# A change to a kernel

A Trainium2 kernel in raw Bass. Each change is traced through the code before it is run; then its result is given, and at the end why.

## The inputs

From the reference program:

~~~python
D_MODEL = 1024
BATCH = 1
SEQ = 256
DEPTH = 1
GRID_W = 64
CTX_LEN = 256
M_HEADS = 8
M_QK_DIM = 64
M_V_DIM = 128
M_QK = M_HEADS * M_QK_DIM
M_V = M_HEADS * M_V_DIM
M_CHUNK = 64
H_HEADS = 8
H_K_DIM = 128
H_V_DIM = 128
H_K = H_HEADS * H_K_DIM
H_V = H_HEADS * H_V_DIM
H_CHUNK = 16
FFN_HIDDEN = 2816
N_MOD = 9
EPS = 1e-6
PROJ_SIZES = (M_QK, M_QK, M_V, M_V, 2 * M_HEADS, 2 * M_HEADS,
              H_K, 2 * H_K, H_V, H_V, D_MODEL, D_MODEL)
DEPTH_2 = 2
D_FF = 2816
NSA_HEADS = 8
NSA_GROUPS = 2
NSA_HPG = NSA_HEADS // NSA_GROUPS
NSA_DH = 64
CMP_BLOCK = 32
CMP_STRIDE = 16
CMP_HIDDEN = 256
SEL_BLOCK = 64
SEL_TOPN = 16
WINDOW = 512
Q_BLOCK = 64
GLA_HEADS = 4
GLA_DK = 128
GLA_DV = 256
GLA_RANK = 16
GLA_TAU = 16.0
GLA_CHUNK = 64
REL_BUCKETS = 32
REL_MAX_DIST = 1024
NEG = -1e30
D_IN = sum(W_IN_SPLITS)
_drawn_inputs = setup_inputs
def setup_inputs(seed=0):
    out = dict(first_inputs(seed))
    for name, value in second_inputs(seed + 1).items():
        if name != "x":
            out[name + "_2"] = value
    return out
def setup_inputs(seed=0):
    import zlib
    import numpy as np
    out = dict(_drawn_inputs(seed))
    spreads = {}
    factors = {'mlstm_norm': 4.247,
     'hgrn_lb_logits': 5.844,
     'hgrn_norm': 2.743,
     'cmp_pos_k_2': 4.309,
     'gla_a_b_2': 2.905,
     'ffn2_norm': 3.015}
    for name, (base, spread) in spreads.items():
        noise = np.random.default_rng([zlib.crc32(name.encode()), seed]).standard_normal(out[name].shape)
        drawn = base * np.exp(spread * noise) if base else spread * noise
        out[name] = jnp.asarray(drawn.astype(out[name].dtype))
    for name, factor in factors.items():
        out[name] = (out[name] * factor).astype(out[name].dtype)
    return out
~~~

## The kernel

This version passes the check below. Parts that the changes do not touch are left out, as marked.

~~~python
import math
import numpy as np
import concourse.bass as bass
from concourse import mybir
from contextlib import ExitStack
F32 = mybir.dt.float32
F32R = mybir.dt.float32r
I32 = mybir.dt.int32
ALU = mybir.AluOpType
ACT = mybir.ActivationFunctionType
AX = mybir.AxisListType
P = 128
D = 1024
KD = D // P
S = 256
ST = S // P
F = 2816
FT = F // P
N = 512
CW = 4
FIRST = 16512
SLOTS = 4
# ... lines 23 to 28 left out
def build(nc, t, out):
    ctx = ExitStack()
    with ctx:
# ... lines 32 to 39 left out
        AT_XT = FIRST + 4 * SLOTS * CW * N
        AT_ARENA = AT_XT + 4 * KD * 2 * S
        def parts(name, at, *shape):
            return nc.alloc_sbuf_tensor_at(name, [P, *shape], F32R, offset=at)
# ... lines 44 to 70 left out
        gT = room(0, FT, 2 * S)
# ... lines 72 to 76 left out
        sum_c = [room(FT * 2 * S, 2, N), room(25600, 2, N)]
        xTl = room(13312, KD, 2 * S)
        xTl_r = parts("xT_low_parts", AT_ARENA + 4 * 13312, KD, 2 * S)
        high = parts("ring_high", AT_ARENA + 4 * 17408, SLOTS, CW * N)
# ... lines 81 to 86 stand in the diff
        cross = room(3072, 2, 2, S)
        both = room(4096, 2, 2, S)
# ... lines 89 to 99 left out
        Hm = room(10240, ST, D)
# ... lines 101 to 106 left out
        hTm_high, hTm_low = (parts(name, AT_ARENA + 4 * at, KD, S) for name, at in (("hTm_high", 17408), ("hTm_low", 19456)))
        hTx_high, hTx_low = (parts(name, AT_ARENA + 4 * at, KD, S) for name, at in (("hTx_high", 10240), ("hTx_low", 13312)))
        yTm_high, yTm_low = (parts(name, AT_ARENA + 4 * at, KD, S) for name, at in (("yTm_high", 6144), ("yTm_low", 8192)))
        part = room(4096, 4, N)
# ... lines 111 to 117 left out
        qh = room(12288, 4, S)
        QP = [room(10240 + 1024 * d, 4, S) for d in range(2)]
        KX = [room(13312 + 2048 * d, 2, 4, S) for d in range(2)]
# ... lines 121 to 130 left out
        rows = xn[:, :, :].rearrange("p a b -> p (a b)")
# ... lines 132 to 201 left out
        r2 = room(7168, ST, D)
        hT_high, hT_low = (parts(name, AT_ARENA + 4 * at, KD, S) for name, at in (("hT_high", 20080), ("hT_low", 22128)))
# ... lines 204 to 222 left out
        pair = [ctx.enter_context(nc.psum_tensor(f"pair{i}", [P, 2, N], F32)) for i in range(4)]
        bank = [pair[i // 2][:, i % 2, :] for i in range(8)]
        acc, trb, misc = bank[0:4], bank[4:6], bank[6:8]
        side = bank[2:4]
# ... lines 227 to 232 left out
        read = [sem(f"chunk_read{i}") for i in range(SLOTS)]
# ... lines 234 to 244 left out
        prod4_done = sem("wide_hidden")
        gh4_done = sem("wide_hidden_high")
# ... lines 247 to 253 left out
        evac = [sem(f"evacuated{i}") for i in range(4)]
        tr_full = sem("transposed")
        tr_out = sem("transposed_out")
# ... lines 257 to 289 left out
        hm_half = sem("matrix_memory_normed")
# ... lines 291 to 319 left out
        side_out = [sem(f"side_products_out{i}") for i in range(2)]
# ... lines 321 to 330 left out
        gm1_sig = sem("second_merge_gate_sigmoid")
# ... lines 332 to 354 left out
        dg_full = sem("diagonal_products")
        kx_done = sem("recurrence_keys")
# ... lines 357 to 366 left out
        class Count:
            def __init__(self):
                self.block = 0
                self.f = self.fstep = self.dn = self.full = self.turn = 0
                self.chunk = self.acc = self.tr = self.bc = self.resid = self.squares = self.sd = self.rstd = self.turned = self.split = self.seq = 0
                self.hn = self.y = self.d = self.e = self.g = self.a = self.p = 0
                self.raw = self.scaled = 0
# ... lines 374 to 380 stand in the diff
                return m
            return FIRST_MIX + layer * (MIX - len(PLAIN)) + sum(i not in PLAIN for i in range(m))
# ... lines 383 to 438 left out
        def _(pe):
            c = Count()
            owed = []
            def mm(o, l, r, start, stop, inc=None):
                m = pe.matmul(o, l, r, start=start, stop=stop)
                if inc is not None:
                    m.then_inc(inc, 1)
                elif owed:
                    m.then_inc(owed.pop(), 1)
            def chunk_wait(n, i=None, per=0):
                pe.wait_ge(loaded[n % SLOTS], up(16 * (n // SLOTS + 1), i, 16 * per))
# ... lines 450 to 554 left out
            def ffn(nt, raw=None, raw_next=False, double=False, bias=False):
# ... lines 556 to 598 left out
                def up_steps(j, f, steps):
                    for half, ks in steps:
                        if f == 0 and half == 0 and raw is None:
                            pe.wait_ge(x_split, c.split - (KD - max(ks.stop, 2) if nt == 4 else 2 - ks.start // 2))
                        o = pair[f % 2][:, half, :]
                        for k in ks:
                            wl, wh = weights(j, 2 * k + half, P)
                            last = half == 1 and k == KD - 1
# ... lines 607 to 618 left out
                def down_tile(j, i):
# ... lines 620 to 626 left out
                    pe.wait_ge(gl4_done if nt == 4 else g_done, c.f + fs[last_chunk] + 1)
# ... lines 628 to 634 stand in the diff
                            pe.wait_ge(prod4_done, c.f + FT)
                        wl, wh = weights(j, 2 * (f % 2) + n, N)
# ... lines 637 to 661 left out
            def down(nt, kt, src):
                for n in range(2):
                    for k in range(kt):
                        q = n * kt + k
                        ch = c.chunk + q // CW
                        if q % CW == 0:
                            chunk_wait(ch)
# ... lines 669 to 712 left out
            def flips(src, u, ready=None, value=None):
                if ready is not None:
                    pe.wait_ge(ready, value)
                for t_ in range(2):
                    if c.tr >= 4:
                        pe.wait_ge(tr_out, c.tr - 3)
                    for j in range(4):
                        m = pe.transpose(turn[c.tr % 4][:, j * P:(j + 1) * P],
                                         src[:, t_, (4 * u + j) * P:(4 * u + j + 1) * P], ident[:, :])
                    m.then_inc(tr_full, 1)
                    c.tr += 1
            def mlstm():
# ... lines 725 to 756 left out
                def values(h):
                    if h >= 1:
                        pe.wait_ge(h_done, h)
                    for d in range(2):
                        pe.wait_ge(pm_done, 2 * h + d + 1)
                        for tt in range(2):
                            keys = [n for n in range(4) if n >= 2 or (n <= tt if d == 0 else n >= tt)]
                            for n in keys:
                                m = pe.matmul(misc[d][:, tt * 129:(tt + 1) * 129],
# ... lines 766 to 788 stand in the diff
                    for i in range(4):
                        g, t_ = divmod(i, 2)
                        n, ts_ = c.acc + i, slice(t_ * P, (t_ + 1) * P)
                        if (part_, i) in between:
                            between[part_, i]()
                        if part_ == 0:
                            bank_wait(n)
                        if i == 0:
                            pe.wait_ge(tr_out, turned - 2 + 2 * part_)
                        for k in range(CW):
                            wl, wh = mix_weights(CW * (2 * part_ + g) + k, slice(0, N), t_ == 0)
                            k_, last = CW * part_ + k, part_ == 1 and k == CW - 1
                            whole = src[0][part_] if type(src[0]) is list else src[0]
                            mm3(acc[n % 4], whole[:, k_, ts_], src[1][:, k_, ts_], wl, wh, k_ == 0, last,
                                acc_full if last else None)
                        if t_:
                            owed.append(read[(c.chunk + 2 * part_ + g) % SLOTS])
                        if raw_next and part_ and i:
                            turn_raw("quad", i - 1, c.acc)
                c.acc += 4
                c.chunk += 4
                c.mix += 4
# ... lines 811 to 840 left out
            def level(hg, l, d):
# ... lines 842 to 845 left out
                if B < 64:
                    if 7 * hg + l:
                        pe.wait_ge(lv_p[d], 7 * hg + l)
                    for i in range(8):
                        st, hh = divmod(i, 4)
                        for half in range(2):
                            ks = slice(st * P + 64 * half, st * P + 64 * half + 64)
                            mm(b[64 * half:64 * half + 64, 64 * i:64 * i + 64], K[:, hh, ks], Q[:, hh, ks],
                               True, True, lv_a[d] if i == 7 and half else None)
                elif B == 64:
                    if hg:
                        pe.wait_ge(half_out, hg)
                    for i in range(8):
                        st, hh = divmod(i, 4)
# ... lines 860 to 862 left out
                else:
                    pe.wait_ge(lv_p[d], 7 * hg + 6)
                    for hh in range(4):
# ... lines 866 to 881 stand in the diff
                    pe.wait_ge(lv_g[d], 9 * hg + 9)
                for hh in range(4):
                    bank_wait(c.acc)
                    for st in range(2):
                        for d in range(2):
                            m = pe.matmul(acc[c.acc % 4][:, st * S:(st + 1) * S],
                                          KX[d][:, 1, hh, st * P:(st + 1) * P], QP[d][:, hh, :],
                                          start=d == 0, stop=d == 1)
                    m.then_inc(acc_full, 1)
# ... lines 891 to 903 stand in the diff
                            mm(acc[c.acc % 4][:, hh * P:(hh + 1) * P], src, vi[:, n, hh * P:(hh + 1) * P],
                               n == 0, n == 3, acc_full if n == 3 and hh == 3 else None)
                    c.acc += 1
            def hgrn():
                pe.wait_ge(permuted, 1)
                def beside(hg, l):
# ... lines 910 to 939 left out
            def bias_toeplitz():
                pe.wait_ge(bias_dma, 32)
                pe.matmul(bank[7][0:H, 0:RW], table, onehot, start=True, stop=True).then_inc(bias_rows, 1)
            def side_wait():
# ... lines 944 to 951 stand in the diff
                return ring_r[:, slot].rearrange("p a b -> p (a b)")[:, at], mix_high(len(mix_chunk) - 2, m)[:, at]
            def group_done():
                owed.append(read[(c.chunk + 1) % SLOTS])
                c.chunk += 2
                c.mix += 2
            def pre_bank():
                if c.pre >= 8:
                    pe.wait_ge(pre_out[c.pre % 8], c.pre // 8)
                c.pre += 1
                return bank[pre_of(c.pre - 1)]
            def pre_settled(banks):
                for n in range(c.pre - 8, c.pre):
# ... lines 964 to 970 stand in the diff
                for part in range(2):
                    if turned is not None:
# ... lines 973 to 979 stand in the diff
                               pre_full if k == KD - 1 else None)
                        if first and part == 0 and b is fs[0][0]:
                            first()
                    for b, ts_ in ts:
                        for k in range(CW * part, CW * part + CW):
                            wl, wh = mix_weights(k, slice(0, width), True)
                            mm3(b[:, 0:width], whole[:, k, ts_], rest[:, k, ts_], wl, wh, k == 0, k == KD - 1,
                                pre_full if k == KD - 1 else None)
                    if part == 0:
                        owed.append(read[c.chunk % SLOTS])
# ... lines 990 to 1001 stand in the diff
                        ts_ = slice(t_ * P, (t_ + 1) * P)
                        for k in range(CW * part, CW * part + CW):
                            wl, wh = mix_weights(k, slice(0, N), n == 0)
                            inc = None
                            if k == KD - 1:
                                inc = side_full
                            elif last and n and k == CW - 1:
                                inc = read[c.chunk % SLOTS]
                            mm3(b, src[0][:, k, ts_], src[1][:, k, ts_], wl, wh, k == 0, k == KD - 1, inc)
# ... lines 1011 to 1028 stand in the diff
                for ht in range(2):
                    mm(b[:, 32 * ht:32 * ht + 32], cmp_part[:, x, ht * P:(ht + 1) * P], sel, True, True,
# ... lines 1031 to 1110 left out
                def values(j):
                    if c.ns + j:
                        pe.wait_ge(ns_h, c.ns + j)
                    pe.wait_ge(ns_pa, 2 * (c.ns + j) + 2)
                    pe.wait_ge(ns_pb, 2 * (c.ns + j) + 2)
                    b = out_bank
                    for kind in range(2):
                        for g, f in enumerate(halves):
                            pe.matmul(b[f, 0:S], vsw[:, 0, kind * P + 64 * g:kind * P + 64 * g + 64],
                                      PT[:, g, kind * 384:kind * 384 + S], start=kind == 0, stop=False)
                    for g, f in enumerate(halves):
                        pe.matmul(b[f, 0:S], vcmp[:, g, :], PT[0:15, g, 768:1024], start=False, stop=False)
                    for kind in range(2):
                        for g, f in enumerate(halves):
                            m = pe.matmul(b[f, P:S], vsw[:, 1, kind * P + 64 * g:kind * P + 64 * g + 64],
                                          PT[:, g, kind * 384 + S:kind * 384 + 384], start=False, stop=kind == 1)
                    m.then_inc(ns_o, 1)
# ... lines 1128 to 1150 left out
            def layer():
                ffn(2, raw=("down", c.resid - 4), raw_next=True, double=not c.layer)
                mix_chunk.append(c.chunk)
                c.mix = 0
                c.split += 4
                c.layer += 1
# ... lines 1157 to 1169 stand in the diff
                pre_group((0,), (0, 1), 16, 280, 280)
                m = c.pre - 3
# ... lines 1172 to 1179 left out
                for n in range(4):
# ... lines 1181 to 1186 left out
                    for k in range(CW):
                        wl, wh = mix_weights(CW * g + k, slice(0, N), t_ == 0)
                        mm3(b, oaT_high[:, k, ts_], oaT_low(k)[:, ts_], wl, wh, k == 0, k == CW - 1,
                            side_full if k == CW - 1 else None)
                    c.side += 1
                    if t_:
# ... lines 1193 to 1200 stand in the diff
                    for n in (c.side - 2, c.side - 1):
                        pe.wait_ge(side_out[n % 2], n // 2 + 1)
                assert c.acc % 4 == 0
# ... lines 1204 to 1217 left out
        def _(act):
# ... lines 1219 to 1337 left out
            def split(b, j):
                ch = block_chunk[b] + j
                act.wait_ge(loaded[ch % SLOTS], 16 * (ch // SLOTS + 1))
                act.activation(high[:, ch % SLOTS, :],
                               ring[:, ch % SLOTS].rearrange("p a b -> p (a b)"), ACT.Copy).then_inc(high_ready, 1)
            def mix_split(l, m):
                ch = mix_chunk[l + 1] + m
                act.wait_ge(loaded[ch % SLOTS], 16 * (ch // SLOTS + 1))
                if l < 0 and m >= 3:
                    if m in (24, 25):
                        act.wait_ge(permuted, 1)
                    before = mix_chunk[0] + (m - 3 if m < 24 else 19 if m < 26 else m - 2 if m < 46 else max(43, m - 4))
                    act.wait_ge(read[before % SLOTS], before // SLOTS + 1)
                for half in (slice(0, 2 * N), slice(2 * N, 4 * N)):
                    act.activation(mix_high(l, m)[:, half], ring[:, ch % SLOTS].rearrange("p a b -> p (a b)")[:, half],
                                   ACT.Copy).then_inc(mix_high_ready, 1)
            def flips_high(dst, u, grid=False):
                for t_ in range(2):
                    act.wait_ge(tr_full, c.tr + 1)
                    o, src = turned_pair(dst, u, t_, turn[c.tr % 4], grid)
                    act.activation(o, src, ACT.Copy).then_inc(tr_high, 1)
                    c.tr += 1
            def ffn(nt, then_ffn=False, then_mix=None, raw=False, double=False):
                def root_take():
                    c.raw += 1
                    act.wait_ge(root_full, c.raw)
# ... lines 1364 to 1372 stand in the diff
                        act.wait_ge(prod4_done, f - 1)
                    act.activation(sil4[:, f % 2, :], pair[f % 2][:, 0, :], ACT.Silu).then_inc(sil4_done, 1)
                def cross_copy(f):
# ... lines 1376 to 1378 left out
                    act.activation(cross[:, f % 2, :, :], pair[f % 2][:, :, S:2 * S], ACT.Copy).then_inc(cross_done, 1)
                def gate(f):
# ... lines 1381 to 1387 left out
                    act.activation(sil2[:, f % 2, :], both[:, f % 2, 0, :], ACT.Silu).then_inc(sil_done, 1)
# ... lines 1389 to 1431 left out
            def mlstm():
# ... lines 1433 to 1443 left out
                for j in range(4):
                    act.wait_ge(pre_full, c.pre + 1)
                    act.activation(km[:, j, :], bank[pre_of(c.pre)][:, :], ACT.Identity,
                                   bias=bF[:, 4 + j:5 + j]).then_inc(pre_out[c.pre % 8], 1)
# ... lines 1448 to 1475 left out
                def sides(last):
                    for n in (last - 1, last):
                        act.wait_ge(side_out[n % 2], n // 2 + 1)
                for s in range(H):
# ... lines 1480 to 1486 left out
                    if s == 5:
# ... lines 1488 to 1497 stand in the diff
                act.activation(ssq[:, :], ssq[:, :], ACT.Sqrt).then_inc(hn_sd, 1)
                mix_split(-1, 21)
                flips_high(hTm_high, 0)
                act.activation(grid_low[:, :, S:2 * S], xTl_r[:, :, S:2 * S], ACT.Copy).then_inc(ctx_kept, 1)
# ... lines 1502 to 1515 left out
            def hgrn():
# ... lines 1517 to 1534 left out
                def query(hg, j):
                    act.wait_ge(acc_full, c.acc + 1)
                    act.activation(qh[:, j, :], acc[c.acc % 4][:, 0:S], ACT.Silu,
                                   bias=bF[:, 8 + 4 * hg + j:9 + 4 * hg + j]).then_inc(evac[c.acc % 4], 1)
# ... lines 1539 to 1653 left out
            def attention():
# ... lines 1655 to 1661 left out
                def turned(j, g):
# ... lines 1663 to 1666 left out
                    act.activation(PT[0:15, g, 768:896], head_banks[g][0][0:15, 384:N], ACT.Copy).then_inc(ns_pa, 1)
                def output(j):
                    act.wait_ge(ns_o, c.ns + j + 1)
                    act.activation(oaT_high[:, j, :], out_bank[:, 0:S], ACT.Copy).then_inc(oa_high, 1)
# ... lines 1671 to 1683 left out
                def values(n):
                    g, t_ = divmod(n, 2)
                    side_take((vb[:, t_, g * N:(g + 1) * N], lambda b: b[:, :], ACT.Identity, rstd[:, t_:t_ + 1]))
                def sigmoid_rest(v, done):
                    for n in (c.side - 2, c.side - 1):
                        act.wait_ge(side_out[n % 2], n // 2 + 1)
# ... lines 1690 to 1698 left out
                def merge_gate_(n, dst, done):
                    g, t_ = divmod(n, 2)
                    side_take((dst[:, t_, g * N:(g + 1) * N], lambda b: b[:, :], ACT.Exp, minus_root[:, t_:t_ + 1]))
                    if n == 3:
                        sigmoid_rest(dst, done)
                def beside(s):
# ... lines 1705 to 1724 stand in the diff
                        decays()
                    if s in (6, 7):
                        c.side += 2 if s == 6 else 1
# ... lines 1728 to 1736 left out
            def layer(l):
# ... lines 1738 to 1745 left out
                act.dma_start(gainC, t["ggain"][l:l + 1].to_broadcast([P, D])).then_inc(layer_in, 16)
# ... lines 1747 to 1762 stand in the diff
                for t_ in range(2):
# ... lines 1764 to 1767 left out
                act.activation(spare[:, :], ident[:, 0:1], ACT.Copy).then_inc(ga_exp, 1)
# ... lines 1769 to 1822 left out
        def _(dve):
# ... lines 1824 to 2000 left out
            def mix_low(l, m, halves=(0, 1)):
                slot = (mix_chunk[l + 1] + m) % SLOTS
                for n in halves:
                    half = slice(2 * n * N, 2 * (n + 1) * N)
                    dve.wait_ge(mix_high_ready, 2 * split_before(l, m) + n + 1)
                    w = ring[:, slot].rearrange("p a b -> p (a b)")[:, half]
                    dve.tensor_tensor(out=ring_r[:, slot].rearrange("p a b -> p (a b)")[:, half], in0=w,
                                      in1=mix_high(l, m)[:, half], op=ALU.subtract).then_inc(mix_low_ready, 1)
            def flips_low(high_, low_, u, grid=False):
                for t_ in range(2):
# ... lines 2011 to 2014 left out
                    dve.tensor_tensor(out=o, in0=src, in1=h, op=ALU.subtract).then_inc(tr_out, 1)
                    c.tr += 1
            def ffn(nt, update, then_ffn=False, then_mix=None, raw=False, double=False, bias=False, double_next=False):
# ... lines 2018 to 2028 left out
                def product_wide(f):
                    dve.wait_ge(sil4_done, f + 1)
                    dve.tensor_tensor(out=gT[:, f, :], in0=sil4[:, f % 2, :], in1=pair[f % 2][:, 1, :],
# ... lines 2032 to 2038 stand in the diff
                    dve.tensor_tensor(out=both[:, f % 2, :, :], in0=pair[f % 2][:, :, 0:S], in1=cross[:, f % 2, :, :],
# ... lines 2040 to 2278 left out
            def hgrn():
# ... lines 2280 to 2342 left out
                for hg in range(2):
# ... lines 2344 to 2350 left out
                    for d in range(2):
                        mix_low(-1, 28 + 8 * hg + 2 * d)
                        for j in range(4):
                            h = 4 * hg + j
# ... lines 2355 to 2361 stand in the diff
                        step(ins)
                        dve.tensor_tensor(out=QP[d], in0=qh, in1=FX[d][:, 0], op=ALU.mult).then_inc(lv_g[d], 1)
# ... lines 2364 to 2370 left out
                    for l in range(LEVELS):
                        for d in range(2):
                            update(hg, l, d)
                            if l < 6:
# ... lines 2375 to 2381 stand in the diff
                            mix_low(-1, LOWS[hg][l])
# ... lines 2383 to 2396 left out
                for tt in range(2):
                    b = acc[c.acc % 4]
                    ins = normed(1, tt, lambda hh, cols: b[:, hh * P:(hh + 1) * P])
                    ins.then_inc(evac[c.acc % 4], 1)
                    dve.wait_ge(evac[c.acc % 4], c.acc // 4 + 1)
                    c.acc += 1
                dve.memset(spare[:, :], 0.0).then_inc(hx_half, 1)
            def merge_second():
# ... lines 2405 to 2409 left out
                for g in range(2):
                    for t_ in range(2):
# ... lines 2412 to 2416 left out
                        dve.wait_ge(evac[n % 4], n // 4 + 1)
# ... lines 2418 to 2453 left out
            def compress_part(x):
                pre_give(lambda b: dve.tensor_copy(cmp_part[:, x, :], b[:, 0:S]))
# ... lines 2456 to 2459 left out
            def attention(l):
                def maxima(j, g):
                    h = PAIRS * g + j
                    if g == 0:
                        dve.wait_ge(ns_s, c.ns + j + 1)
                    if c.ns + j:
                        dve.wait_ge(ns_t, 2 * (c.ns + j - 1) + g + 1)
                    L = Lb[:, g, :]
                    for i, (lo, hi) in enumerate(SEGMENTS):
                        tt = i % 2
                        if i < 4:
                            src = head_banks[g][i // 2][:, (P if tt else 0):(P + S if tt else P)]
                            b = TB[:, h, 0 if tt else P:S]
                        else:
                            src = head_banks[g][0][:, 384 + 16 * tt:384 + 16 * tt + hi - lo]
                            b = TB[:, h, (31 if tt else 159):S:16]
                        ins = dve.tensor_tensor_reduce(L[:, lo:hi], src, b, 1.0, MASK_FLOOR, ALU.add, ALU.max,
                                                       mx[:, g, i:i + 1])
                    step(ins)
                    dve.tensor_scalar(mx[:, g, :], mx[:, g, :], -1.0, None, ALU.mult).then_inc(ns_m, 1)
# ... lines 2480 to 2525 left out
                def collect_far():
# ... lines 2527 to 2535 left out
                    dve.wait_ge(side_out[(c.side - 1) % 2], (c.side - 1) // 2 + 1)
                    dve.wait_ge(side_out[c.side % 2], c.side // 2)
# ... lines 2538 to 2571 left out
                def output_low(j):
                    dve.wait_ge(oa_high, c.ns + j + 1)
# ... lines 2574 to 2583 stand in the diff
                        scale(j, g)
                    beside(2 * j)
# ... lines 2586 to 2590 left out
            def layer(l):
# ... lines 2592 to 2598 stand in the diff
                dve.wait_ge(mix_root_out, c.layer)
                def rooted_take(dst, rows=P, scale=1.0):
                    pre_give(lambda b: dve.scalar_tensor_tensor(out=dst, in0=b[0:rows, 0:S], scalar=scale,
                                                                in1=rootM[0:rows, :], op0=ALU.mult, op1=ALU.mult))
                for x in range(2):
                    def blocks(b):
                        step(dve.tensor_tensor(out=kk_rooted[:, x, :], in0=b[:, 0:S], in1=rootM, op=ALU.mult))
                        for g in range(2):
                            for half in range(2):
                                f = slice(64 * half, 64 * half + 64)
                                src = kk_rooted[64 * g:64 * g + 64, x, 16 * half:16 * half + 240]
                                ins = dve.tensor_tensor(out=KK[f, x, :, 15 * g:15 * g + 15],
                                                        in0=src.rearrange("p (c l) -> p l c", l=16),
                                                        in1=pos[f, x, :].unsqueeze(2).to_broadcast([64, 16, 15]),
# ... lines 2613 to 2632 stand in the diff
                mix_low(l, 13)
                pre_give(lambda b: dve.tensor_copy(kcT[:, 0:15], b[:, 0:15]))
                c.pre += 1
# ... lines 2636 to 2673 left out
                step(normed(0))
# ... lines 2675 to 2683 stand in the diff
                for n in (c.side - 2, c.side - 1):
                    dve.wait_ge(side_out[n % 2], n // 2 + 1)
                def merged(n):
                    g, t_ = divmod(n, 2)
                    part = merge[:, n, :]
                    cols = slice(g * N, (g + 1) * N)
                    dve.wait_ge(gm1_sig, l + 1)
                    side_give(lambda b: dve.tensor_tensor(out=part, in0=b[:, :], in1=r2[:, t_, cols], op=ALU.mult))
                    m = c.side - 1
                    dve.wait_ge(side_out[m % 2], m // 2 + 1)
# ... lines 2694 to 2817 left out
def groups_of(w, col_lists):
    k = w.shape[0] // P
    for cols in col_lists:
        g = np.zeros((P, k, N), np.float32)
        g[:, :, :len(cols)] = w[:, cols].reshape(k, P, len(cols)).transpose(1, 0, 2)
        yield g
def kernel(**inputs):
# ... lines 2825 to 2828 left out
    tiles = []
    def add(w, col_lists):
        for g in groups_of(w, col_lists):
            tiles.extend(g[:, k] for k in range(g.shape[1]))
# ... lines 2833 to 2835 left out
        for part in range(2):
# ... lines 2837 to 2851 left out
        for of, i in order:
# ... lines 2853 to 2872 left out
    WI = np.cumsum([0, 512, 768, 24, 512, 512, D, 16, D, 2 * D])
    QA, KV, GA, QB, KB, VB, AL, RB, GM = WI[:9]
    head_pairs = np.concatenate([np.concatenate([h * 64 + r(64), (h + 4) * 64 + r(64)]) for h in range(4)])
    for l in range(2):
        w2 = v["w_in_2"][l]
        def ffn(a, b, c_):
# ... lines 2879 to 2891 stand in the diff
        add(v["w_branch_gla_2"][l], halves)
# ... lines 2893 to 2896 left out
    for n, at in enumerate((I0, I0 + 8, F0, F0 + 8)):
# ... lines 2898 to 2944 left out
~~~

## The check

Each version is built for the chip and then run in the instruction-level simulator with its race detector on. The run must end, and the outputs must be finite and agree with the reference within bounds. A version can fail by a data race, a semaphore race, a deadlock, NaN or inf, wrong values, a read of memory that it has not written, or a refusal by the build. The simulator fills memory that was never written with NaN and refuses most reads of bytes that still belong to an earlier tile.

## Change 1, to the kernel above

~~~diff
--- before.py
+++ after.py
@@ -81,6 +81,12 @@
         AT_XN = AT_ARENA + 4 * ARENA + 4 * 2 * ST * D
         gh4 = parts("g_high_wide", AT_XN, 2, 2 * S)
         gl4 = parts("g_low_wide", AT_XN + 4 * D, 2, 2 * S)
+        gh4_last = parts("g_high_wide_last", AT_ARENA + 4 * 13312, 2 * S)
+        gl4_last = parts("g_low_wide_last", AT_ARENA + 4 * 13824, 2 * S)
+        def wide_hidden(f):
+            if f == FT - 1:
+                return gh4_last[:, :], gl4_last[:, :]
+            return gh4[:, f % 2, :], gl4[:, f % 2, :]
         gf = room(0, 2, S)
         gh2 = parts("g_high", AT_ARENA + 4 * 1024, 4, S)
         gl2 = parts("g_low", AT_ARENA + 4 * 2048, 4, S)
@@ -374,7 +380,7 @@
                 self.lf = self.ns = self.layer = self.at = self.mod = self.side = self.glo = self.mix = self.trh = self.pre = 0
         block_chunk = []
         mix_chunk = []
-        PLAIN = (4, 5, 8, 9)
+        PLAIN = (3, 5, 7, 9)
         MIX, FIRST_MIX = 40, 52
         def split_before(layer, m):
             if layer < 0:
@@ -628,7 +634,7 @@
                     passes = [(f, t_, n) for f in fs for n in range(2) for t_ in range(nt)] if not last_chunk else \
                              [(f, t_, n) for n in range(2) for t_ in range(nt) for f in fs]
                     for f, t_, n in passes:
-                        gh, gl = (gh4[:, f % 2, :], gl4[:, f % 2, :]) if nt == 4 else (gh2[:, f % 4, :], gl2[:, f % 4, :])
+                        gh, gl = wide_hidden(f) if nt == 4 else (gh2[:, f % 4, :], gl2[:, f % 4, :])
                         if not last_chunk and f == fs[1] and (n, t_) == (0, 0):
                             pe.wait_ge(gl4_done if nt == 4 else g_done, c.f + f + 1)
                         if nt == 4 and f == 0 and n == 1 and t_ == 0:
@@ -766,23 +772,26 @@
                                               Pm[d][:, n, tt * P:(tt + 1) * P], va[:, n, h, :],
                                               start=n == keys[0], stop=n == keys[-1])
                     m.then_inc(pv_full, 1)
+                def first_values():
+                    for n in (c.side - 2, c.side - 1):
+                        pe.wait_ge(side_out[n % 2], n // 2 + 1)
+                    values(0)
                 pre_settled((0, 1, 4, 5, 6))
                 for s in range(H):
                     if s >= 2:
                         values(s - 1)
                     if s % 2 == 0:
                         scores(s)
-                    if s == 1:
-                        for n in (c.side - 2, c.side - 1):
-                            pe.wait_ge(side_out[n % 2], n // 2 + 1)
-                        values(0)
-                    side_pair(both, (2, 3) if s in (0, 2) else (0, 1), last=s != 1)
+                    side_pair(both, (2, 3) if s in (0, 2) else (0, 1), last=s != 1, early=first_values if s == 1 else None)
                 values(H - 1)
                 side_pair(both, between=lambda: flips(Hm, 0, hm_half, 1))
                 pe.wait_ge(p_done, 2 * H)
-                for n in (c.side - 2, c.side - 1):
-                    pe.wait_ge(side_out[n % 2], n // 2 + 1)
-                quad((hTm_high, hTm_low), {(0, 2): lambda: flips(Hm, 1, hm_half, 2)})
+                def second_flips():
+                    for n in (c.side - 2, c.side - 1):
+                        pe.wait_ge(side_out[n % 2], n // 2 + 1)
+                    flips(Hm, 1, hm_half, 2)
+                assert c.acc % 4 == 0
+                quad((hTm_high, hTm_low), {(0, 2): second_flips})
             def quad(src, between, raw_next=False):
                 turned = c.tr + 2
                 for part_ in range(2):
@@ -866,16 +875,17 @@
                         mm(b[:, hh * P:(hh + 1) * P], K[:, hh, d * P:(d + 1) * P], Q[:, hh, P - d * P:S - d * P],
                            True, True, lv_a[d] if hh == 3 else None)
             def diagonal(hg):
-                pe.wait_ge(kx_done, 2 * hg + 2)
                 if hg:
                     pe.wait_ge(dg_out, hg)
-                for i in range(8):
-                    st, hh = divmod(i, 4)
-                    for half in range(2):
-                        ks = slice(st * P + 64 * half, st * P + 64 * half + 64)
-                        for d in range(2):
-                            mm(bank[6][64 * half:64 * half + 64, 64 * i:64 * i + 64], KX[d][:, 0, hh, ks], qh[:, hh, ks],
-                               d == 0, d == 1, dg_full if d and i == 7 and half else None)
+                for hh in range(4):
+                    pe.wait_ge(kx_done, 5 * hg + 2 + hh)
+                    for st in range(2):
+                        at = 64 * (4 * st + hh)
+                        for half in range(2):
+                            ks = slice(st * P + 64 * half, st * P + 64 * half + 64)
+                            for d in range(2):
+                                mm(bank[6][64 * half:64 * half + 64, at:at + 64], KX[d][:, 0, hh, ks], qh[:, hh, ks],
+                                   d == 0, d == 1, dg_full if d and hh == 3 and st and half else None)
             def context(hg):
                 pe.wait_ge(cx_done, hg + 1)
                 for d in range(2):
@@ -891,13 +901,14 @@
                     c.acc += 1
             def head_values(hg):
                 pe.wait_ge(pl_done, hg + 1)
-                for n in range(c.at, c.at + 4):
-                    pe.wait_ge(evac[n % 4], n // 4 + 1)
                 for tt in range(2):
                     if hg and tt:
                         flips(Hx, 0, hx_half, 1)
                     bank_wait(c.acc)
                     for hh in range(4):
+                        m = c.at + hh
+                        if tt == 0:
+                            pe.wait_ge(evac[m % 4], m // 4 + 1)
                         for n in range(4):
                             at = slice(hh * S + tt * P, hh * S + tt * P + P)
                             src = Pl[:, hh, n, tt * P:(tt + 1) * P] if n < 2 else Pc[:, n - 2, at]
@@ -944,8 +955,8 @@
                 if c.side >= 2:
                     pe.wait_ge(side_out[c.side % 2], c.side // 2)
                 return side[c.side % 2]
-            def mix_weights(k, cols, wait):
-                m, slot = c.mix + k // CW, (c.chunk + k // CW) % SLOTS
+            def mix_weights(k, cols, wait, apart=1):
+                m, slot = c.mix + k // CW * apart, (c.chunk + k // CW * apart) % SLOTS
                 if wait and k % 2 == 0:
                     pe.wait_ge(mix_low_ready, 2 * split_before(len(mix_chunk) - 2, m) + k % CW // 2 + 1)
                 at = slice(k % CW * N + cols.start, k % CW * N + cols.stop)
@@ -964,7 +975,7 @@
                     if pre_of(n) in banks:
                         pe.wait_ge(pre_out[n % 8], n // 8 + 1)
             def pre_group(features, tokens=(), rows=P, cols=None, width=N, x=None, span=S, turned=None, between=None,
-                          first=None):
+                          first=None, beside=None):
                 whole, rest = x or x_parts
                 fs = [(pre_bank(), j * P if cols is None else cols) for j in features]
                 ts = [(pre_bank(), slice(t_ * P, (t_ + 1) * P)) for t_ in tokens]
@@ -973,7 +984,7 @@
                         pe.wait_ge(x_split, turned - (0 if part else 2 if span == S else CW))
                     for b, at in fs:
                         for k in range(CW * part, CW * part + CW):
-                            wl, wh = mix_weights(k, slice(at, at + rows), True)
+                            wl, wh = mix_weights(k, slice(at, at + rows), True, 2 if beside else 1)
                             mm(b[0:rows, 0:span], wl, whole[:, k, 0:span], k == 0, False)
                             mm(b[0:rows, 0:span], wh, rest[:, k, 0:span], False, False)
                             mm(b[0:rows, 0:span], wh, whole[:, k, 0:span], False, k == KD - 1,
@@ -990,12 +1001,26 @@
                         if between:
                             pe.wait_ge(x_split, turned)
                             between()
-                group_done()
-            def side_pair(src, tiles=(0, 1), last=True, between=None):
+                        if beside is not None:
+                            index = c.pre
+                            cmp_bank = pre_bank()
+                            compress(beside, 0, cmp_bank)
+                if beside is None:
+                    group_done()
+                    return None
+                owed.append(read[(c.chunk + 2) % SLOTS])
+                compress(beside, 1, cmp_bank)
+                owed.append(read[(c.chunk + 3) % SLOTS])
+                c.chunk += 4
+                c.mix += 4
+                return index
+            def side_pair(src, tiles=(0, 1), last=True, between=None, early=None):
                 for part in range(2):
                     for n, t_ in enumerate(tiles):
                         if between and part and n:
                             between()
+                        if early and not part and n:
+                            early()
                         b = side[(c.side + n) % 2]
                         if part == 0 and c.side + n >= 2:
                             pe.wait_ge(side_out[(c.side + n) % 2], (c.side + n) // 2)
@@ -1011,18 +1036,14 @@
                 if last:
                     group_done()
                 c.side += 2
-            def compress(x):
-                b = pre_bank()
-                for l in range(16):
-                    ch = c.chunk + l // 8
-                    if l % 8 == 0:
-                        chunk_wait(ch)
+            def compress(x, part, b):
+                ch = c.chunk + 1 + 2 * part
+                chunk_wait(ch)
+                for l in range(8 * part, 8 * part + 8):
                     g = slice(32 * (l % 4), 32 * (l % 4) + 32)
                     inc = pre_full if l == 15 else read[ch % SLOTS] if l == 7 else None
                     mm(b[g, 0:S], KK[:, x, l, :],
                        ring[:, ch % SLOTS, l // 2 % CW, (l % 2) * S:(l % 2 + 1) * S], l < 4, l >= 12, inc)
-                group_done()
-                return c.pre - 1
             def compress_sum(x, m):
                 pe.wait_ge(pre_out[m % 8], m // 8 + 1)
                 b = pre_bank()
@@ -1157,13 +1178,11 @@
                 at = c.resid - 4
                 pre_group(range(4), turned=c.split, between=mix_root_row, first=lambda: turn_raw("down", 3, at))
                 pe.wait_ge(mix_root_out, c.layer)
-                pre_group(range(4))
                 pe.wait_ge(layer_in, LAYER * c.layer)
                 pe.wait_ge(layer_masks, 16)
-                first = compress(0)
-                pre_group(range(4))
+                first = pre_group(range(4), beside=0)
+                second = pre_group(range(4), beside=1)
                 compress_sum(0, first)
-                second = compress(1)
                 pre_group(range(4))
                 key_out()
                 compress_sum(1, second)
@@ -1193,8 +1212,8 @@
                         owed.append(read[(c.chunk + g) % SLOTS])
                 c.chunk += 2
                 c.mix += 2
-                pe.wait_ge(tr_out, c.tr)
-                side_pair((hT_high, hT_low))
+                pe.wait_ge(tr_out, c.tr - 2)
+                side_pair((hT_high, hT_low), early=lambda: pe.wait_ge(tr_out, c.tr))
                 c.y += 4
                 side_pair((hT_high, hT_low), between=lambda: flips(y2, 0, y_done, c.y - 2))
                 def sums_settled():
@@ -1364,9 +1383,9 @@
                     act.activation(rootB, bank[5][:, 0:S], ACT.Copy).then_inc(root_out, 1)
                 def hidden_high(f):
                     act.wait_ge(prod4_done, f + 1)
-                    if f >= 2:
+                    if 2 <= f < FT - 1:
                         act.wait_ge(g4_read, f - 1)
-                    act.activation(gh4[:, f % 2, :], gT[:, f, :], ACT.Copy).then_inc(gh4_done, 1)
+                    act.activation(wide_hidden(f)[0], gT[:, f, :], ACT.Copy).then_inc(gh4_done, 1)
                 def gate_wide(f):
                     act.wait_ge(up4_full, f + 1)
                     if f >= 2:
@@ -1488,10 +1507,12 @@
                         sides(11)
                         act.activation(om, om, ACT.Sigmoid).then_inc(hn_gate, 1)
                     if s == 7:
+                        mix_split(-1, 2 * s + 5)
                         sides(15)
                         act.activation(gmx, gmx, ACT.Sigmoid).then_inc(merge_gate, 1)
                         act.activation(grid_high[:, :, S:2 * S], xT_r[:, :, S:2 * S], ACT.Copy).then_inc(ctx_kept, 1)
-                    mix_split(-1, 2 * s + 5)
+                    else:
+                        mix_split(-1, 2 * s + 5)
                 mix_split(-1, 20)
                 head_squares(H - 1)
                 act.wait_ge(hn_var, 1)
@@ -1705,20 +1726,19 @@
                     l = c.layer - 1
                     if s == 6:
                         act.wait_ge(rb_done, c.layer)
+                        for i in range(2):
+                            merge_gate_(i, r2, gm1_sig)
                     for i in range(2):
                         n = 2 * (s % 2) + i
-                        if s != 6:
-                            mix_split(l, 16 + 2 * s + i)
+                        mix_split(l, 16 + 2 * s + i)
                         if s < 2:
                             values(n)
                         elif s < 4:
                             gate(n)
                         elif s < 6:
                             merge_gate_(n, y2, gm_sig)
-                        else:
+                        elif s == 7:
                             merge_gate_(n, r2, gm1_sig)
-                        if s == 6:
-                            mix_split(l, 16 + 2 * s + i)
                     if s == 1:
                         log_decays()
                     elif s == 4:
@@ -1747,16 +1767,16 @@
                 mix_split(l, 2)
                 act.wait_ge(mix_root_full, c.layer)
                 act.activation(rootM, bank[5][:, 0:S], ACT.Copy).then_inc(mix_root_out, 1)
-                mix_split(l, 3)
+                mix_split(l, 4)
                 mix_split(l, 6)
-                mix_split(l, 7)
+                mix_split(l, 8)
                 mix_split(l, 10)
-                c.pre += 13
+                mix_split(l, 11)
+                c.pre += 14
                 compress_act(0)
-                mix_split(l, 11)
                 mix_split(l, 12)
                 mix_split(l, 13)
-                c.pre += 6
+                c.pre += 5
                 compress_act(1)
                 mix_split(l, 14)
                 c.pre += 1
@@ -2032,7 +2052,7 @@
                                       op=ALU.mult).then_inc(prod4_done, 1)
                 def hidden_low(f):
                     dve.wait_ge(gh4_done, f + 1)
-                    dve.tensor_tensor(out=gl4[:, f % 2, :], in0=gT[:, f, :], in1=gh4[:, f % 2, :],
+                    dve.tensor_tensor(out=wide_hidden(f)[1], in0=gT[:, f, :], in1=wide_hidden(f)[0],
                                       op=ALU.subtract).then_inc(gl4_done, 1)
                 def both_sum(f):
                     dve.wait_ge(cross_done, c.f + f + 1)
@@ -2355,7 +2375,7 @@
                             dve.wait_ge(evac[c.acc % 4], c.acc // 4 + 1)
                             k, f = KX[d][:, :, j, :], FX[d][:, :, j, :]
                             keys = dve.tensor_scalar(k, k, omlb[:, d, h:h + 1], None, ALU.mult)
-                            if j == 3:
+                            if d or j == 3:
                                 keys.then_inc(kx_done, 1)
                             ins = dve.tensor_scalar(f, f, omlb[:, d, h:h + 1], lb[:, d, h:h + 1], ALU.mult, ALU.add)
                             c.acc += 1
@@ -2375,7 +2395,7 @@
                                 collect(hg, l, d)
                         if l == 0:
                             mix_low(-1, 31 + 8 * hg)
-                        if l == 3:
+                        if l == 1:
                             context_keys(1).then_inc(cx_done, 1)
                         beside(hg, l)
                         if l in LOWS[hg]:
@@ -2574,10 +2594,10 @@
                     dve.tensor_tensor(out=oaT_low(j), in0=out_bank[:, 0:S], in1=oaT_high[:, j, :],
                                       op=ALU.subtract).then_inc(ns_h, 1)
                 for j in range(PAIRS):
+                    for g in range(2):
+                        maxima(j, g)
                     if j:
                         output_low(j - 1)
-                    for g in range(2):
-                        maxima(j, g)
                     if j == PAIRS - 1:
                         near_operands()
                     for g in range(2):
@@ -2592,7 +2612,6 @@
                 c.layer += 1
                 ffn(2, rooted, then_mix=l, raw=True, double=l == 0)
                 mix_low(l, 2)
-                mix_low(l, 3)
                 dve.memset(KK[:, :, :, 30:32], 0.0)
                 step(dve.memset(Lb[:, :, 768:800], 0.0))
                 dve.wait_ge(layer_in, LAYER * c.layer)
@@ -2613,20 +2632,21 @@
                                                         op=ALU.add)
                         return ins
                     pre_give(blocks)
+                mix_low(l, 4)
                 for j in range(2):
                     rooted_take(kk[:, j, :])
-                mix_low(l, 6)
                 for j in range(4):
                     rooted_take(qa[:, j, :], scale=64 ** -0.5)
+                mix_low(l, 6)
                 compress_part(0)
-                mix_low(l, 7)
-                mix_low(l, 10)
+                mix_low(l, 8)
                 for j in range(4):
                     rooted_take(qhL[:, j, :], scale=128 ** -0.5)
+                compress_part(1)
                 c.pre += 1
+                mix_low(l, 10)
+                mix_low(l, 11)
                 compress_hid(0)
-                compress_part(1)
-                mix_low(l, 11)
                 mix_low(l, 12)
                 for j in range(4):
                     rooted_take(khL[:, j, :])
@@ -2675,9 +2695,10 @@
                 normed(1).then_inc(hn_out, 1)
                 c.hn += 1
                 branch(1)
-                mix_low(l, 32)
+                mix_low(l, 32, (0,))
                 branch(2)
                 flips_low(hT_high, hT_low, 0)
+                mix_low(l, 32, (1,))
                 flips_low(hT_high, hT_low, 1)
                 branch(3)
                 mix_low(l, 33)
@@ -2879,13 +2900,15 @@
             add_ffn(np.concatenate([v[a][l], v[b][l]], 1), v[c_][l], 2)
         ffn("ffn1_w_gate_2", "ffn1_w_up_2", "ffn1_w_down_2")
         kv = [KV + n * P + r(P) for n in range(6)]
-        def add_w1(name):
+        def add_beside(cols, name):
             w1 = v[name][l].reshape(2, 16, 64, S).transpose(0, 2, 1, 3).reshape(P, KD, N)
-            tiles.extend(w1[:, k] for k in range(KD))
-        add(w2, [np.concatenate([kv[0], kv[1], kv[2], kv[4]]), QA + head_pairs])
-        add_w1("cmp_k_w1_2")
-        add(w2, [QB + r(N)])
-        add_w1("cmp_v_w1_2")
+            for g in groups_of(w2, [cols]):
+                for part in range(2):
+                    for of in (g, w1):
+                        tiles.extend(of[:, k] for k in range(CW * part, CW * part + CW))
+        add(w2, [np.concatenate([kv[0], kv[1], kv[2], kv[4]])])
+        add_beside(QA + head_pairs, "cmp_k_w1_2")
+        add_beside(QB + r(N), "cmp_v_w1_2")
         add(w2, [KB + r(N), np.concatenate([kv[3], kv[5], GA + r(24), AL + r(16)]), VB + r(N), VB + N + r(N),
                  RB + r(N), RB + N + r(N), GM + r(N), GM + N + r(N), GM + D + r(N), GM + D + N + r(N)])
         add(v["w_branch_nsa_2"][l][head_pairs], halves)
~~~

### Trace

1. The diff, hunk by hunk.
 - `gh4_last`, `gl4_last`: arena words 13312 to 14336; `wide_hidden(f)` picks them at f = 21.
 - `PLAIN` becomes (3, 5, 7, 9).
 - PE `down_tile` reads through `wide_hidden`.
 - PE mlstm: side waits move into `first_values` and `second_flips`.
 - `diagonal`: `kx_done` is waited on per head.
 - `head_values`: `evac` waits are spread over hh.
 - `mix_weights` gains `apart`; `pre_group` gains `beside`; `side_pair` gains `early`; `compress` is split by part.
 - PE `layer`: two projections now carry a compression each; `tr_out` is waited on in two stages.
 - ACT: `hidden_high`, mlstm splits, `beside` order, splits 4 and 8 replace 3 and 7, `c.pre` steps change.
 - DVE: `hidden_low`, `kx_done` increments, `context_keys` at l == 1, `maxima` before `output_low`, `mix_low` order, mix 32 in halves.
 - Host: `add_beside` interleaves projection and w1 chunks.

2. Wide hidden buffers. `xTl = room(13312, KD, 2 * S)` covers 13312 to 17408, so the new buffers lie on its k = 0 and k = 1. Is xTl still being read? `hidden_high(21)` waits `prod4_done` 22, which follows `sil4_done` 22, which follows `up4_full` 22, after the last up product. gT ends at 22 * 512 = 11264 and the first `sum_c` at 12288, both below 13312. ACT writes the high part, then DVE waits `gh4_done` 22 and writes the low part; PE waits `gl4_done` for the last chunk. Dropping the `g4_read` wait at f = 21 is covered by the private space. The next transposes write token columns that coincide with the columns of each t_; their exact place on PE is in left-out lines.

3. Chunk order on the host. kv gives m = 0, 1. `add_beside` gives m = 2 (QA, k 0 to 3), 3 (w1), 4 (QA, k 4 to 7), 5 (w1), then 6, 7, 8, 9 in the same way for QB. PLAIN (3, 5, 7, 9) names exactly the w1 chunks. ACT splits 2, 4, 6, 8, 10, 11 and DVE lows 2, 4, 6, 8, 10, 11 agree.

4. Bank order of the pre counter, relative to the layer. PE: kv 0-3, QA 4-7, cmp 8, QB 9-12, cmp 13, sum 14, KB 15-18, key_out 19, sum 20. ACT adds 14 and takes index 14, then adds 5 to reach 20. DVE: 2 blocks, 2 kk, 4 qa, part(0) at 8, 4 qhL, part(1) at 13, skip 14. The three agree. For KK, the bank of index 8 waits for the release of index 0 and index 13 for that of index 5, so both blocks have been written before their compressions.

5. `kx_done`: d = 0 increments only at j = 3 (1), d = 1 at each j (4), 5 per hg. The wait `5 * hg + 2 + hh` gives 2, 3, 4, 5 and then 7, 8, 9, 10. Each value covers d = 1 head hh. This closes. `head_values` waits for head hh before it reads Pc at hh, so each read keeps its wait.

6. Weights of the first combined group. Does `apart` reach the right chunk for both calls? The line is `mix_weights(k, slice(at, at + rows), True, 2 if beside else 1)`. The calls are `pre_group(range(4), beside=0)` and `beside=1`. The other tests in `pre_group` compare `beside` with None, but here 0 is false, so the first call passes apart = 1.

7. First call by hand, with C = c.chunk and c.mix = 2. Part 0, k 0 to 3: m = 2, slot C, correct. Then `owed.append(read[C % 4])`, and `compress(0, 0, b)` works on ch = C + 1. The matmul at l = 0 pays the owed read of C. The matmul at l = 7 carries `read[(C + 1) % 4]`, which releases the w1 chunk.
 Part 1, k = 4: m = 2 + 1 * 1 = 3, slot (C + 1) % 4. The QA weights lie in chunk C + 2 (m = 4). The wait is `2 * split_before(l, 3) + 1`. The sum over range(3) is 3, and over range(4) is also 3 because 3 is in PLAIN. The threshold therefore equals that of chunk 4, is reached, and nothing hangs.
 `wl` then reads `ring_r[:, (C + 1) % 4]`, the slot just released, and `wh` reads `mix_high(l, 3)`, which no split of this layer wrote.

8. Does anything order those reads against the refill? Slot (C + 1) % 4 is next filled by chunk C + 5, m = 7. The load code is left out, but the read semaphores exist per slot and the increment at l = 7 is the only release of C + 1 in this call. The later appends are for C + 2 and C + 3. The four features times four k of part 1 read that slot after the release. Their only wait, on `mix_low_ready`, concerns the split of chunk 4, not the refill. `loaded` of C + 5 is not waited on before them either. A DMA write into the slot and the PE reads are unordered. The Trainium skill says engines run independently and unsynchronised access to the same memory is a hazard.

9. Values. Even if the refill comes late, k 4 to 7 of the QA projection are multiplied by w1 data and a stale high part, so the queries of the attention branch would be finite and wrong. The high slot was likely written earlier, so NaN is unlikely. The second call, beside = 1, gives apart = 2, m = 6 and 8, slots C and C + 2, which is right.

10. Remaining places. `side_pair(early=...)` calls between n = 0 and n = 1 of part 0: tile 0 needs the first token flips only, and `tr_out` c.tr - 2 covers the u = 0 flips that part 0 reads; c.tr is reached before tile 1. `context_keys(1)` at l == 1 touches KX in left-out lines, so whether `diagonal` has finished cannot be told here. In `maxima` before `output_low`, the writes go to Lb and mx and the order against `out_bank` is kept by `oa_high`. ACT's s == 6 order puts both merge gates first and both splits after; PE's order there is left out.

11. Weighing. The first certain fault is the falsy `beside=0`: on every schedule part 1 reads a ring slot whose release was already signalled at l = 7. The race detector should report the refill of chunk C + 5 against those PE reads. Wrong values in the queries are the second effect and would surface only if the detector stayed silent. The forecast is a data race on the weight ring.

Verdict before the run: it fails with a data race (chance of passing: 3 in 100).

### Result

The version read memory that it had not written, or went out of bounds.

~~~text
RuntimeError: Attempt to read data for sbuf tensor ring_parts_49 (id: 9) accessed memory that's potentially conflicting with
  - ring (line 33, 
~~~

## Trying a fix

Steps 6 and 7 found it: `2 if beside else 1` sends `beside=0` to chunk C + 1, m = 3. The message's `ring_parts_49` is likely `ring_r`, conflicting with `ring`, whose raw w1 data no split rewrote. It is cut after `(line 33,`. The other printed tests of `beside` already compare with None.

~~~diff
--- before.py
+++ after.py
@@ -985,5 +985,5 @@
                     for b, at in fs:
                         for k in range(CW * part, CW * part + CW):
-                            wl, wh = mix_weights(k, slice(at, at + rows), True, 2 if beside else 1)
+                            wl, wh = mix_weights(k, slice(at, at + rows), True, 2 if beside is not None else 1)
                             mm(b[0:rows, 0:span], wl, whole[:, k, 0:span], k == 0, False)
                             mm(b[0:rows, 0:span], wh, rest[:, k, 0:span], False, False)
~~~

Part 1 of both combined groups now reads m + 2 and slot C + 2, which ACT splits and DVE rewrites; the w1 chunks C + 1 and C + 3 are read only through `ring`. No count or space changes. The bank indices and the split order agree by recount. The risk is a second fault later in the layer, hidden so far: the reordered merge gates at s == 6, or the early waits. Passing is more likely than not. Chance of passing: 72 in 100.

The patched version passed the check.

The run confirms that testing `beside` against `None` ends the refused read; the patched version was not run on a chip. The patch cures the fault and gives up nothing: both compressions still run beside their projections, and no wait was added. The printed code shows no other place to mend. No run tested the remaining hunks of the change alone. That `ring_parts_49` is `ring_r` stays a reading of left-out lines.

## Why change 1 failed

The rule comes from the check: most reads of bytes that still belong to an earlier tile are refused, here a read through one tensor of bytes last written through an overlapping one. Before the change, each projection's two chunks were adjacent and the w1 chunks were read by `compress` alone, through `ring`, so a step of one chunk was always right.

A chip has no such name check, but by the code the unsplit compression weights would stand in for the low part in half of the query projection's contraction, so the results would be wrong there too (not run).

The trace in hindsight. Steps 6 and 7 found the cause; the outcome was misjudged in steps 9 and 11. Step 7 noted that `wl` reads `ring_r` in the slot of the w1 chunk, yet step 9 asked only what the values would be. Step 7's claim that no split of this layer wrote `mix_high(l, 3)`, and the stale high part of step 9, are unsupported: the lines of `mix_high` are left out, and if it counts splits as `split_before` does, m = 3 and m = 4 name the same high part.

The trace did not ask under which name the bytes were last written. `parts` allocates separate F32R tensors at given addresses, and `compress` itself reads the w1 chunk through `ring`. If the refill has not landed, the slot holds the w1 load, and if it has, it holds another plain load, both under `ring`. The race of step 8 stands by the printed waits, with the load code left out, but a report of it needs the refill as well. The refusal does not need the refill, and step 11 did not weigh it.

Step 2 left the exact place of the next transposes on PE to left-out lines; the patched version keeps those buffers, as it does the hunks of step 10.

To carry over. When an optional index is tested for truth in one line and against `None` in the others, run index 0 by hand. When the wrong slot is then read, check under which overlapping tensor name its bytes were last written before ranking a race first.
